# A change to a kernel

A Trainium2 kernel in raw Bass. Each change is traced through the code before it is run; then its result is given, and at the end why.

## The inputs

From the reference program:

~~~python
D_MODEL = 1024
BATCH = 1
SEQ = 256
DEPTH = 2
HEAD_DIM = 64
MOBA_HEADS = D_MODEL // (2 * HEAD_DIM)
MOBA_BLOCK = 256
MOBA_TOPK = 3
NSA_HEADS = D_MODEL // (2 * HEAD_DIM)
NSA_KV_GROUPS = 2
NSA_HEADS_PER_GROUP = NSA_HEADS // NSA_KV_GROUPS
NSA_CMP_BLOCK = 32
NSA_CMP_STRIDE = 16
NSA_CMP_HIDDEN = 256
NSA_SLC_BLOCK = 64
NSA_TOPN = 16
NSA_WINDOW = 512
NSA_FORCE_SCORE = 1e6
FOX_HEADS = D_MODEL // HEAD_DIM
D_FF = 4 * D_MODEL
REL_BUCKETS = 32
REL_MAX_DISTANCE = 1024
QUERY_BLOCK = 128
SEQ_ALIGN = MOBA_BLOCK
RMS_EPS = 1e-5
NEG_INF = -1e30
MOBA_W = MOBA_HEADS * HEAD_DIM
NSA_W = NSA_HEADS * HEAD_DIM
NSA_KV_W = NSA_KV_GROUPS * HEAD_DIM
EVEN_SPLITS = (MOBA_W, MOBA_W, MOBA_W, NSA_W) + (NSA_KV_W,) * 6 + (3 * NSA_HEADS,)
EVEN_IN = sum(EVEN_SPLITS)
FOX_W = FOX_HEADS * HEAD_DIM
ODD_SPLITS = (FOX_W, FOX_W, FOX_W, FOX_HEADS)
ODD_IN = sum(ODD_SPLITS)
N_BIAS_HEADS = MOBA_HEADS + NSA_HEADS
DEPTH_2 = 1
ATTN_HEADS = 8
ATTN_QK_DIM = 32
Q_BLOCK = 128
def setup_inputs(seed=0):
    out = dict(first_inputs(seed))
    for name, value in second_inputs(seed + 1).items():
        if name != "x":
            out[name + "_2"] = value
    return out
def setup_inputs(seed=0):
    import zlib
    import numpy as np
    out = dict(_drawn_inputs(seed))
    spreads = {}
    factors = {'mix_norm': 3.726,
     'cmp_pos_k': 7.781,
     'lambda_q1_2': 8.0,
     'lambda_k1_2': 8.0,
     'lambda_q2_2': 3.782,
     'lambda_k2_2': 34.928,
     'attn_subln_g_2': 2.985,
     'conv_b_2': 3.722,
     'ffn2_post_g_2': 3.587}
    for name, (base, spread) in spreads.items():
        noise = np.random.default_rng([zlib.crc32(name.encode()), seed]).standard_normal(out[name].shape)
        drawn = base * np.exp(spread * noise) if base else spread * noise
        out[name] = __import__('jax').numpy.asarray(drawn.astype(out[name].dtype))
    for name, factor in factors.items():
        out[name] = (out[name] * factor).astype(out[name].dtype)
    return out
~~~

## The kernel

This version passes the check below. Parts that the changes do not touch are left out, as marked.

~~~python
from contextlib import ExitStack
from itertools import groupby
import numpy as np
import concourse.bass as bass
from concourse import mybir
F32 = mybir.dt.float32
F32R = mybir.dt.float32r
BF16 = mybir.dt.bfloat16
ALU = mybir.AluOpType
ACT = mybir.ActivationFunctionType
AX = mybir.AxisListType.X
NEG = -1e30
D = 1024
KT = 8
T = 256
FF = 32
F2 = 22
# ... lines 18 to 23 stand in the diff
    chunks = []
    def cols(name, layer, ntiles, ks, per):
        pieces = []
        for runs in ntiles:
            for k in ks:
                pieces.append([(name, layer, k * 128, c, w) for c, w in runs])
        for i in range(0, len(pieces), per):
            chunks.append([p for q in pieces[i:i + per] for p in q])
    def toks(name, layer, c, w, ks, per):
        for i in range(0, len(ks), per):
            chunks.append([(name, layer, k * 128, c, w) for k in ks[i:i + per]])
    def tiles(c, n):
        return [[(c + 128 * i, 128)] for i in range(n)]
# ... lines 37 to 39 left out
    first = chunks[0]
# ... lines 41 to 46 left out
    for half in range(2):
# ... lines 48 to 62 left out
    def ffn(p):
        pieces = []
        for j in range(F2):
            for name in (p + "_w_gate_2", p + "_w_up_2"):
# ... lines 67 to 73 stand in the diff
    toks("w_in_2", 0, 4096, 16, k8, 8)
    cols("w_in_2", 0, tiles(0, 8), k8, 16)
    toks("w_in_2", 0, 1024, 512, k8, 4)
    half = [("w_out_2", 0, k * 128, n * 128, 128) for k in MIXK for n in range(4)]
# ... lines 78 to 82 left out
def pack(inputs):
    out = []
    for chunk in plan():
        parts = []
# ... lines 87 to 92 left out
        out.append(np.ascontiguousarray(np.concatenate(parts, axis=1)).reshape(-1))
# ... lines 94 to 102 left out
def constants():
# ... lines 104 to 118 left out
    put("ndist", np.concatenate([diag, -(d + 128), diag], axis=1))
    put("valid", np.stack([(i >= 31) * 1.0, np.ones(128)], axis=1))
    dist = 255 - np.arange(512)
    bucket = np.where(dist < 0, 32, sum((dist >= b).astype(int) for b in BOUNDS))
# ... lines 123 to 129 stand in the diff
_at = 0
for _n, _w in VECS:
    VEC_AT[_n] = (_at, _w)
    _at += _w
NVEC = _at
def vectors(inputs):
    def col(a):
        return np.ascontiguousarray(np.asarray(a).reshape(-1, 128).T)
    def row(a):
        return np.broadcast_to(np.asarray(a).reshape(1, -1), (128, np.asarray(a).size))
# ... lines 140 to 142 left out
    conv = np.concatenate([col(inputs["conv_w_2"][0][w])[:, :, None] for w in range(4)], axis=2).reshape(128, 48)
    parts = {
        "mix0": col(inputs["mix_norm"][0]), "mix1": col(inputs["mix_norm"][1]),
        "mlp0": col(inputs["mlp_norm"][0]), "mlp1": col(inputs["mlp_norm"][1]),
# ... lines 147 to 153 stand in the diff
        "ssmg": col(inputs["ssm_norm_g_2"]),
        "bf": row(inputs["odd_b_forget"]), "dtb": row(inputs["dt_bias_2"]), "alog": row(inputs["a_log_2"]),
        "lam": row(np.concatenate([np.asarray(inputs[f"lambda_{n}_2"]).reshape(-1) for n in ("q1", "q2", "k1", "k2")])),
        "posk": col(inputs["cmp_pos_k"][0]), "posv": col(inputs["cmp_pos_v"][0]),
        "w2k": np.concatenate([inputs["cmp_k_w2"][0][:128], inputs["cmp_k_w2"][0][128:]], axis=1),
# ... lines 159 to 165 stand in the diff
class Eng:
    def __init__(self, g, step):
        self.g, self.step, self.n, self.met = g, step, 0, {}
    def wait_ge(self, sem, value):
        if self.met.get(sem.name, 0) < value:
            self.met[sem.name] = value
            self.g.wait_ge(sem, value)
    def wait(self, token):
        if token:
            self.wait_ge(*token)
    def link(self, ins):
        ins.then_inc(self.step, 1)
        self.n += 1
    def settle(self):
        if self.n:
            self.wait_ge(self.step, self.n)
class Gemm:
    def __init__(self, name, kind, nt, nk, per, drain, kmajor=0, after=2, fixed=(), wide=False):
        self.name, self.kind, self.nt, self.nk, self.per = name, kind, nt, nk, per
        self.drain, self.kmajor, self.after, self.fixed = drain, kmajor, after, fixed
        self.blocks, self.events = [], []
        self.bank, self.free, self.end, self.out, self.lows = {}, {}, {}, {}, {}
        self.lowered = name in ("up0", "up1", "gate1", "gate2")
        order = []
        if kind == "cols":
            n0 = 0
            if per == 2 * nk:
                n0 = kmajor or 2
                order += [(n, k, n // 2, 2 * k + n if name == "r" else n % 2 * nk + k) for k in range(nk) for n in range(n0)]
            elif kmajor:
                n0 = kmajor
                order += [(n, k, (k * n0 + n) // per, (k * n0 + n) % per) for k in range(nk) for n in range(n0)]
            elif per == nk:
                order += [(n, k, n, k) for n in range(2) for k in range(nk - 1)]
                order += [(n, nk - 1, n, nk - 1) for n in range(2)]
                n0 = 2
# ... lines 202 to 205 left out
            shared = kmajor if wide else 6 if drain == "pg" else nt
# ... lines 207 to 218 left out
        return next((u for u, tiles in enumerate(self.tiles) if n in tiles), 0)
# ... lines 220 to 223 left out
def gemms():
    return [
# ... lines 226 to 252 left out
        Gemm("xt0", "small", 1, 0, 0, "ev_dve"), Gemm("xt1", "small", 1, 0, 0, "ev_dve"),
        Gemm("xt2", "small", 1, 0, 0, "ev_dve"), Gemm("xt3", "small", 1, 0, 0, "ev_dve"),
        Gemm("cb0", "small", 1, 0, 0, "ev_act"), Gemm("cb1", "small", 1, 0, 0, "ev_act"),
        Gemm("mv", "toks", 512, 8, 4, "ev_act"),
# ... lines 257 to 263 stand in the diff
    drained = {"ev_dve": 0, "ev_act": 0, "h_eo": 0, "h_oo": 0, "pg": 0}
    last = {}
    for G in products:
# ... lines 267 to 270 left out
        for p in range(len(G.tiles)):
# ... lines 272 to 274 left out
            drained[G.drain] += len(G.tiles[p]) if G.drain == "pg" else 1
# ... lines 276 to 285 left out
        for i, (n, k, c, at) in enumerate(G.order):
            left_chunk[c], left_pair[pair(n)] = i, i
        seen = set()
        G.first = chunk
        for i, (n, k, c, at) in enumerate(G.order):
            fresh = c not in seen
# ... lines 292 to 294 left out
            signals = left_chunk[c] == i or left_pair[pair(n)] == i
# ... lines 296 to 304 left out
        at = G.events.index(early[-1])
        late = G.events[at + 1:]
        G.events = [x for x in G.events[:at] if x not in early]
# ... lines 308 to 310 left out
    return [e for _, e in ends]
def stream_no(c, at=0):
# ... lines 313 to 319 stand in the diff
    chunks = plan()
    widths = [sum(p[4] for p in c) for c in chunks]
    starts = np.concatenate([[0], np.cumsum([128 * w for w in widths])]).tolist()
    ctx = ExitStack()
    with ctx:
        S = {n: ctx.enter_context(nc.semaphore("s_" + n)) for n in SEMS}
        products = gemms()
        G = {p.name: p for p in products}
# ... lines 328 to 335 left out
        def place(name, n, dt=F32, at=None):
            size = n * (2 if dt == BF16 else 4)
            if at is None:
                o = top[0]
                top[0] += (size + 31) // 32 * 32
                assert top[0] <= nc.sbuf_usable_end, (name, top[0])
            else:
                o = at[0]
                at[0] += (size + 31) // 32 * 32
                assert at[0] <= at[1], (name, at)
            return nc.alloc_sbuf_tensor_at(name, [128, n], dt, offset=o)
# ... lines 347 to 349 left out
        H = place("h", KT * T)
        x_at = top[0]
        XB = place("xb", 2 * KT * T, F32R)
        XH, XL = XB[:, 0:KT * T], XB[:, KT * T:2 * KT * T]
        ah_at = top[0]
        al_at = ah_at + 4 * FF * T
        AB = place("ab", 2 * FF * T, F32R)
        AH, AL = AB[:, 0:FF * T], AB[:, FF * T:2 * FF * T]
# ... lines 358 to 361 left out
        V = place("vecs", NVEC)
# ... lines 363 to 372 left out
        NM = place("nm", 16)
        SM = place("sm", 16)
        RS = place("rs", 16)
        EPS = place("eps", 2)
# ... lines 377 to 384 left out
        PT = [place(f"pt{i}", 384) for i in range(3)]
        TF = [place(f"tf{i}", 512, at=f_at) for i in range(4)]
        SG = [place(f"sg{i}", T, at=f_at) for i in range(2)]
        TMP = [place(f"tmp{i}", 512) for i in range(2)]
        def mid():
            return [top[0], nc.sbuf_usable_end]
        def over(hi):
            return [ah_at + 1024 * hi, ah_at + 1024 * FF], [al_at + 1024 * hi, al_at + 1024 * FF]
        ra, rl, m = *over(KT), mid()
# ... lines 394 to 409 left out
        ra, rl, m = *over(KT + 4), mid()
        o_q = place("o_q", 8 * T, at=ra)
        o_k = place("o_k", 8 * T, at=rl)
        o_v = [place("o_v0", D, at=ra), place("o_v1", D, at=rl)]
# ... lines 414 to 416 left out
        (ra, rl), m = over(12), mid()
        ra = [ra[0], ah_at + 1024 * (F2 + 2)]
        U = place("m_u", 12 * 259, at=rl)
        m_k = place("m_k", 4 * T, at=rl)
# ... lines 421 to 426 stand in the diff
        m_d = [place(f"m_d{i}", 512, at=xs_at) for i in range(2)]
        m_xdt = [place(f"m_xdt{i}", D, at=[o + 8192, o + 12288]) for i, o in enumerate((ah_at, al_at))]
        m_eb = [place(f"m_eb{i}", 384, at=[o, o + 1536]) for i, o in
                enumerate((ah_at + 1024, ah_at + 2560, al_at + 1024, al_at + 2560))]
        DT, ADT, NA = CQ[:, 0:32], CQ[:, 32:64], CQ[:, 64:96]
# ... lines 432 to 437 stand in the diff
            return C[:, o:o + w]
        def v_(name, i=0, n=None):
            o, w = VEC_AT[name]
            return V[:, o + i:o + i + (w - i if n is None else n)]
# ... lines 442 to 447 left out
        def tile(k):
            return slice(k * T, k * T + T)
# ... lines 450 to 473 left out
        def hi_to(e, c):
            while e.split < min(c + 1, len(chunks)):
# ... lines 476 to 479 left out
                if i >= HLN:
                    e.wait_ge(S["gemm"], end_of[i - HLN])
# ... lines 482 to 508 left out
        def sp_gemm(e, p):
            for kind, i in p.events:
                if kind == "chunk":
                    fetch_to(e, i + 2)
        def act_gemm(e, p, after=None, drain=None, ahead=2, first=None):
            for kind, i in p.events:
                if kind == "chunk":
                    hi_to(e, min(i + 2, p.first + p.chunks - 1 + ahead))
                    if first and i == p.first:
                        first(e)
                elif kind == "after":
                    if after:
                        after(e)
                elif drain:
                    drain(e, i)
        def dve_gemm(e, p, behind, after=None, drain=None, ahead=2, first=None, between=None, tight=0):
            for kind, i in p.events:
                if kind == "chunk":
                    lo_to(e, min(i + 2 - behind, p.first + p.chunks - 1 + ahead))
                    if first and i == p.first:
                        first(e)
                    if between and i > p.first:
                        between(e, i - p.first)
                elif kind == "after":
                    if after:
                        lo_to(e, i + 2 - tight)
                        after(e)
                elif drain:
                    drain(e, i)
        def pe_chunk(e, c, at=0):
            e.wait_ge(S["lo"], stream_no(c, at))
            return WH[c % HLN], WL[c % HLN]
        def pe_cols(e, p, ks, xb, ready, after=None, part=slice(None)):
            x2 = xb[:, :].rearrange("p (a t) -> p a t", a=2)
            xh, xl = x2[:, 0, :], x2[:, 1, :]
            special = p.kmajor or (2 if p.per in (p.nk, 2 * p.nk) else 0)
            done = 0
            def wide(n, k, c, at):
                if k == 0:
                    e.wait(p.free[p.unit(n)])
                e.wait_ge(S["hi"], stream_no(c, at))
                ready(e, ks[k])
                e.g.matmul(two(PS[p.bank[p.unit(n)]][:, :]), WH[c % HLN][:, at * 128:at * 128 + 128],
                           x2[:, :, tile(ks[k])], start=k == 0, stop=False, skip_group_check=True)
            def narrow(n, k, c, at):
                e.wait_ge(S["lo"], stream_no(c, at))
                return e.g.matmul(PS[p.bank[p.unit(n)]][:, 256:512], WL[c % HLN][:, at * 128:at * 128 + 128],
                                  xh[:, tile(ks[k])], start=False, stop=k == p.nk - 1, skip_group_check=True)
            def threefold(n, k, c, at):
                if k == 0:
                    e.wait(p.free[p.unit(n)])
                o = PS[p.bank[p.unit(n)]][:, 256 * (n % 2):256 * (n % 2) + 256]
                wh, wl = pe_chunk(e, c, at)
                ready(e, ks[k])
                sl, cs = slice(at * 128, at * 128 + 128), tile(ks[k])
                pair = n < special
                start = k == 0 and (n % 2 == 0 or not pair)
                e.g.matmul(o, wh[:, sl], xh[:, cs], start=start, stop=False, skip_group_check=pair)
                e.g.matmul(o, wh[:, sl], xl[:, cs], start=False, stop=False, skip_group_check=pair)
                return e.g.matmul(o, wl[:, sl], xh[:, cs], start=False, stop=k == p.nk - 1, skip_group_check=pair)
            for (c, split), blocks in groupby(p.blocks[part], lambda block: (block[2], p.split(block[0]))):
                blocks = list(blocks)
                if split:
                    for n, k, _, at, _, _ in blocks:
                        wide(n, k, c, at)
                for n, k, _, at, _, signals in blocks:
                    ins = (narrow if split else threefold)(n, k, c, at)
                    if signals:
                        ins.then_inc(S["gemm"], 1)
                    if k == p.nk - 1:
                        done += 1
                        if after and done == p.after:
                            after(e)
        def pe_toks(e, p, ready, part=slice(None)):
            w = p.nt
            for _, k, c, at, fresh, signals in p.blocks[part]:
                wh, wl = pe_chunk(e, c, at)
# ... lines 586 to 597 left out
        def pe_narrow(e, p, ready, after=None):
# ... lines 599 to 612 left out
        def x_ready(n):
            def ready(e, k):
                e.wait_ge(S["xl"], x_no(n, k))
            return ready
# ... lines 617 to 650 left out
        def pe_finish(n, free, toks=True):
            def f(e):
                for t in free:
                    e.wait(t)
                e.wait_ge(S["d_c"], 16)
                if n > 4:
                    e.wait_ge(S["ysum"], n - 4)
                else:
                    e.wait_ge(S["acc"], acc_no(n, KT - 1, sums_of(n) - 1))
                o = PS[MISC]
                ins = e.g.matmul(o[:, 0:T], c_("ones1024"), ACC[:, :], start=True, stop=True)
                if sums_of(n) == 2:
                    ins = e.g.matmul(o[:, T:2 * T], c_("ones1024"), ACC2[:, :], start=True, stop=True)
                else:
                    for tb in range(2 if toks else 1):
                        ins = e.g.matmul(o[:, T + tb:T + tb + 1], ACC[:, tb * 128:tb * 128 + 128],
                                         c_("ones1024")[:, 0:1], start=True, stop=True)
                ins.then_inc(S["nrm"], 1)
            return f
# ... lines 670 to 673 left out
        def rsqrt_sums(e, w, eps, no):
            e.wait_ge(S["eps"], 1)
            e.g.activation(RB[:, 0:w], PS[MISC][:, 0:w], ACT.Ln,
                           bias=EPS[:, 0:1] if eps == 1e-5 else EPS[:, 1:2]).then_inc(S["rl"], 1)
# ... lines 678 to 681 left out
        def rsqrt_dve(e, a, b, o, factor=1.0):
            e.link(e.g.tensor_tensor(b, o, o, ALU.mult))
            e.settle()
            e.link(e.g.scalar_tensor_tensor(out=b, in0=b, scalar=-0.5 * factor, in1=a, op0=ALU.mult, op1=ALU.mult))
            e.settle()
            return e.g.scalar_tensor_tensor(out=o, in0=b, scalar=1.5 * factor, in1=o, op0=ALU.add, op1=ALU.mult)
        def norm_width(n, toks):
            return T + 2 if toks else T
        def dve_finish(n, eps, toks=True, then=None):
# ... lines 691 to 701 left out
        def act_finish(n, eps, toks=True):
# ... lines 703 to 713 left out
        def dve_to(p, dst, n, by=None):
            def drain(e, u):
                tiles = p.tiles[u]
# ... lines 717 to 736 left out
        def act_toks(p, dst, lo, n):
            def drain(e, tb):
                e.wait_ge(*p.end[tb])
                e.wait_ge(S["r"], n + 1)
                e.g.activation(dst[tb][:, lo:lo + p.nt], PS[p.bank[tb]][:, 0:p.nt], ACT.Copy,
                               scale=rt(tb)).then_inc(S["ev_act"], 1)
            return drain
        class Attention:
# ... lines 745 to 749 left out
            def pv(self, i):
# ... lines 751 to 769 left out
        def act_exp_biased(e, A, i):
# ... lines 771 to 773 left out
            e.g.activation(p[:, 128:384], p[:, 128:384], ACT.Exp, scale=-1.0, bias=nm(i)[:, 1:2],
                           accum_out=sm(i)[:, 1:2]).then_inc(S["ex"], 1)
# ... lines 776 to 783 left out
        def act_turned(e, A, q):
            j = A.pv(q)
            e.wait_ge(S["tp"], j + 1)
            if j >= 3:
                e.wait_ge(S["pv"], j - 3 + 1)
            e.g.activation(PT[j % 3][:, :], PS[A.turn_bank(q)][:, 0:384], ACT.Copy).then_inc(S["pt"], 1)
# ... lines 790 to 800 left out
        def dve_turned(e, A, q):
            j = A.pv(q)
            e.wait_ge(S["tp"], j + 1)
            if j >= 3:
                e.wait_ge(S["pv"], j - 3 + 1)
# ... lines 806 to 809 left out
        def pool_weigh(e, A, q, no, gate=None):
# ... lines 811 to 815 left out
        def act_out(e, dst, src, pv, base):
            e.wait_ge(S["pv"], pv)
            e.g.activation(AH[:, tile(dst)], src, ACT.Copy).then_inc(S["oh"], 1)
        def dve_out(e, dst, src, base):
            e.wait_ge(S["oh"], base + 1)
            e.g.tensor_tensor(AL[:, tile(dst)], src, f32(AH[:, tile(dst)]), ALU.subtract).then_inc(S["ol"], 1)
# ... lines 822 to 825 left out
        def sp_begin(e):
# ... lines 827 to 829 left out
            for i, s in enumerate(halves):
                e.g.dma_start(RAW[1][:, s], w1[:, s]).then_inc(S[f"v{i}"], 16)
# ... lines 832 to 838 stand in the diff
            e.split = 2
            for k in range(KT):
                if k % 2 == 0:
                    s = quarters[k // 2]
                    e.wait_ge(S[f"q{k // 2}"], 16)
                    e.g.activation(WH[0][:, s], RAW[0][:, s], ACT.Copy).then_inc(S["hi"], 1)
# ... lines 845 to 849 left out
            for i, s in enumerate(halves):
                e.wait_ge(S[f"v{i}"], 16)
                e.g.activation(WH[1][:, s], RAW[1][:, s], ACT.Copy).then_inc(S["hi"], 1)
# ... lines 853 to 865 left out
        def pool_begin(e):
# ... lines 867 to 873 left out
                ins = e.g.tensor_scalar(slopeb[:, h * 128:h * 128 + 128], c_("ident"), 2.0 ** -(h + 1), 0.0, ALU.mult,
                                        ALU.add)
# ... lines 876 to 880 left out
            e.wait_ge(S["d_v"], 16)
            e.g.tensor_tensor(g12[:, :], v_("final"), v_("f1pre"), ALU.mult).then_inc(S["const"], 1)
# ... lines 883 to 923 left out
        def act_even(e):
# ... lines 925 to 941 left out
            row = TMP[1][0:16, 0:384]
# ... lines 943 to 1017 left out
                e.g.tensor_copy(TMP[1][0:16, 0:384], PS[3][0:16, 0:384]).then_inc(S["row"], 1)
# ... lines 1019 to 1094 left out
                    e.g.tensor_copy(e_ptc[1][:, :], PS[0][:, 256:512]).then_inc(S["ptc"], 1)
# ... lines 1096 to 1248 left out
            def ready(e, k):
                e.wait_ge(S["ol"], base + k + 1)
# ... lines 1251 to 1343 left out
            def ready(e, k):
                e.wait_ge(S["al"], a_no(l, k // 2))
# ... lines 1346 to 1462 left out
        def pe_odd(e):
# ... lines 1464 to 1476 left out
            for i in range(A.n + 4):
# ... lines 1478 to 1481 left out
                if 0 <= i - 3 < A.n:
                    if i - 3 < 2:
                        e.wait(G["odd"].free.get(A.turn_bank(i - 3)))
                    pe_turn(e, A, i - 3)
                q = i - 5
                if i % 2 and 0 <= q < A.n:
                    d = q // 2
                    b = d % 2
                    if d < 2:
                        e.wait(G["odd"].free.get(b))
                    else:
                        e.wait_ge(S["ol"], 8 + d - 2 + 1)
# ... lines 1494 to 1497 left out
                    for s, v, c in ((slice(0, 256), 0, slice(0, 256)), (slice(128, 256), 1, slice(256, 384))):
                        for x in range(2):
                            ins = e.g.matmul(PS[b][64 * x:64 * x + 64, s], o_v[v][:, 64 * (q + x):64 * (q + x) + 64],
                                             pts[x][:, c], start=v == 0, stop=v == 1)
                            if v:
                                ins.then_inc(S["pv"], 1)
                pe_begun(e, G["oo"], 8, {14: (0, 1), 16: (2, 3), 18: (4, 5)}.get(i, ()))
            pe_cols(e, G["oo"], range(8), AB, o_ready(8), part=slice(12, None))
        def pe_odd_scores(e, h):
# ... lines 1507 to 1512 left out
            if h == 2:
                e.wait(G["odd"].free.get(2))
# ... lines 1515 to 1522 left out
            for x in range(2):
                for at in (0, 256):
                    ins = e.g.matmul(ps[x][:, at:at + 128], identb[:, :], maskqb[:, :], start=False, stop=at == 256,
# ... lines 1526 to 1533 stand in the diff
            return f - 1 if f == 1 else 2
        def act_ffn(e, f):
            p, n = G[f"gate{f}"], 4 if f == 1 else 6
            def turn(j):
                e.wait_ge(S["gp"], f_no(f, j))
                e.g.activation(AH[:, tile(j)], TF[j % 4][:, 0:T], ACT.Copy).then_inc(S["fah"], 1)
            def silu(j):
# ... lines 1541 to 1543 left out
                e.g.activation(SG[j % 2][:, :], TF[j % 4][:, 0:T], ACT.Silu).then_inc(S["gs"], 1)
            def drain(e, u):
                i = p.tiles[u][-1]
                j = i // 2
                if p.split(i):
                    if j >= 4:
                        e.wait_ge(S["fal"], f_no(f, j - 4))
                    act_low(e, p, u, TF[j % 4][:, i % 2 * T:i % 2 * T + T])
                if j and p.tiles[u][0] % 2 == 0:
# ... lines 1553 to 1558 stand in the diff
            def rest(e):
                turn(F2 - 2)
                turn(F2 - 1)
            def combined(e):
                e.wait_ge(S["ra"], 1)
                rsqrt_act(e, RT[:, 0:T], RB[:, 0:T]).then_inc(S["ry"], 1)
# ... lines 1565 to 1578 stand in the diff
                e.wait_ge(S["fah"], f_no(f, j))
                e.g.tensor_tensor(AL[:, tile(j)], TF[j % 4][:, 0:T], f32(AH[:, tile(j)]), ALU.subtract).then_inc(S["fal"], 1)
            def drain(e, u):
# ... lines 1582 to 1592 left out
                else:
                    src = PS[p.bank[u]][:, :]
                    e.wait_ge(*p.end[u])
# ... lines 1596 to 1603 left out
                if f == 1 and 0 <= k < KT:
                    if k == 0:
                        e.settle()
                        e.wait_ge(S["sq"], sq_no(4, KT - 1, 1))
                    e.g.scalar_tensor_tensor(out=H[:, tile(k)], in0=H[:, tile(k)], scalar=v_("final", k, 1), in1=RB2[:, :],
                                             op0=ALU.mult, op1=ALU.mult).then_inc(S["y1"], 1)
            def rest(e):
                turn(F2 - 2)
                turn(F2 - 1)
            if f == 1:
                def after(e):
                    o = PS[MISC]
                    e.wait_ge(S["nrm"], 5)
# ... lines 1617 to 1619 left out
                    e.g.tensor_scalar(TMP[0][:, 0:T], o[:, 0:T], 1e-5, None, ALU.add).then_inc(S["ra2"], 1)
                    e.settle()
                    a, b = RT[:, 0:T], RT[:, T + 2:2 * T + 2]
                    e.g.tensor_scalar(a, SQ[:, 0:T], 0.0, None, ALU.add).then_inc(S["ra"], 1)
                    e.wait_ge(S["ry"], 5)
                    rsqrt_dve(e, a, b, RB[:, 0:T]).then_inc(S["r"], 1)
# ... lines 1626 to 1643 stand in the diff
                e.wait_ge(S["psa"], 3 * at + pair + 1)
                if pair:
                    e.settle()
                    e.link(e.g.tensor_tensor(ACC[:, :], ACC[:, :], q[:, 0:T], ALU.add))
                    e.settle()
                    e.g.tensor_tensor(ACC[:, :], ACC[:, :], q[:, T:2 * T], ALU.add).then_inc(S["psb"], 1)
                    e.wait_ge(S["psb"], 3 * at + pair + 1)
                else:
                    e.g.tensor_tensor(ACC[:, :], q[:, 0:T], q[:, T:2 * T], ALU.add).then_inc(S["psb"], 1)
# ... lines 1653 to 1665 stand in the diff
                e.wait_ge(*p.end[pair])
                ps = PS[p.bank[pair]]
                if pair < 3:
                    if pair == 2:
                        e.wait_ge(S["psb"], 3 * at + 1)
                    e.g.activation(TMP[pair % 2][:, :], ps[:, :], ACT.Square).then_inc(S["psa"], 1)
                else:
                    x = slice(0, T) if pair == 3 else slice(T, 2 * T)
                    e.g.activation(SQ[:, x], ps[:, x], ACT.Square).then_inc(S["pss"], 1)
            act_gemm(e, p, drain=squares, first=first)
            e.wait_ge(S["pmm"], at + 1)
            rsqrt_sums(e, T, 1e-6, ln_no(at=at)).then_inc(S["py"], 1)
        def act_new_tiles(e, at, n):
            for k in range(KT):
                e.wait(post_token(at, k))
                act_split(e, n, k)
            for pair in range(4):
                s = slice(pair * 512, pair * 512 + 512)
# ... lines 1684 to 1690 stand in the diff
                                         op1=ALU.mult).then_inc(S["pg"], 1)
            def add(k):
                e.wait_ge(S["pg"], KT * at + k + 1)
                e.g.tensor_tensor(H[:, tile(k)], H[:, tile(k)], Y[:, tile(k)], ALU.add).then_inc(S["pn_v"], 1)
            e.wait_ge(S["rl"], ln_no(at=at))
            e.link(e.g.tensor_scalar(a, PS[MISC][:, 0:T], 1e-6, None, ALU.add))
# ... lines 1697 to 1708 stand in the diff
            for k in range(1, KT):
                if k + 1 < KT:
                    scale(k + 1)
                add(k)
                dve_split(e, 5 + at, k - 1)
            dve_split(e, 5 + at, KT - 1)
            e.wait_ge(S["ysq"], 4 * at + 4)
            e.link(e.g.tensor_tensor(Y[:, 0:1024], Y[:, 0:1024], Y[:, 1024:2048], ALU.add))
            e.settle()
            e.link(e.g.tensor_tensor(Y[:, 0:512], Y[:, 0:512], Y[:, 512:1024], ALU.add))
            e.settle()
            e.g.tensor_tensor(ACC[:, :], Y[:, 0:256], Y[:, 256:512], ALU.add).then_inc(S["ysum"], 1)
        def pe_post(e, p, at, free):
            o = PS[MISC]
            for t in free:
                e.wait(t)
            e.wait_ge(S["psq"], at + 1)
# ... lines 1726 to 1733 stand in the diff
            o = PS[to.bank[0]]
            e.wait(to.free[0])
# ... lines 1736 to 1746 stand in the diff
        ROUNDS = 13
        MIXED = MIXK
        NORMS = [("grp", 0), ("sub", 0), ("sub", 1), ("grp", 1), ("sub", 2), ("sub", 3)]
# ... lines 1750 to 1765 left out
        def act_mixer(e):
            def silu_u(pair):
                for f in (2 * pair, 2 * pair + 1):
                    e.wait_ge(S["cvd"], f + 1)
                    e.g.activation(uv[:, f, 3:259], TF[f % 4][:, 0:T], ACT.Silu).then_inc(S["cts"], 1)
            def drain_u(e, slot):
# ... lines 1772 to 1774 left out
                if 0 <= pair < 6:
                    e.wait(G["mu"].out[pair])
                    e.wait_ge(S["zero"], 3)
                    for f in (2 * pair, 2 * pair + 1):
                        if f >= 4:
                            e.wait_ge(S["cts"], f - 4 + 1)
                        e.g.activation(TF[f % 4][:, 0:T], uv[:, f, 0:T], ACT.Identity, scale=v_("convw", 4 * f, 1),
                                       bias=v_("convb", f, 1)).then_inc(S["cva"], 1)
# ... lines 1783 to 1793 left out
            def act_decay(e, p):
                for x in range(2):
# ... lines 1796 to 1801 left out
                    e.g.activation(m[:, 256:384], PS[DB[x]][:, 256:384], ACT.Exp,
                                   bias=NA[:, 16 + h:17 + h]).then_inc(S["sx"], 1)
# ... lines 1804 to 1831 left out
            for i in range(ROUNDS):
                for j in (2 * i, 2 * i + 1):
                    if j < A.n:
# ... lines 1835 to 1839 left out
                        e.g.activation(p[:, 128:384], PS[b][:, 128:384], ACT.Exp, bias=nm(j)[:, 1:2],
                                       accum_out=sm(j)[:, 1:2]).then_inc(S["ex"], 1)
# ... lines 1842 to 1862 left out
                    e.g.activation(m_oa[:, tile(s)], PS[OB][:, 0:256], ACT.Copy).then_inc(S["oa"], 1)
# ... lines 1864 to 1911 left out
                        ins = e.g.tensor_scalar(d, c_("ident"), rs(2 * i)[:, tb:tb + 1], 1.0, ALU.mult, ALU.mult)
# ... lines 1913 to 1930 left out
                        ins = e.g.scalar_tensor_tensor(out=c, in0=uv[:, f, w:w + T], scalar=v_("convw", 4 * f + w, 1), in1=c,
                                                       op0=ALU.mult, op1=ALU.add)
# ... lines 1933 to 1993 left out
            e.link(e.g.tensor_scalar(SMALL[:, 180:181], v_("subln"), 1.0 - LAMBDA_INIT, None, ALU.mult))
# ... lines 1995 to 2118 left out
            def ready(e, k):
                e.wait_ge(S["ml"], mixed_no(k))
# ... lines 2121 to 2240 left out
        def _(g):
# ... lines 2242 to 2252 left out
        def _(g):
# ... lines 2254 to 2265 left out
        def _(g):
# ... lines 2267 to 2276 left out
        def _(g):
# ... lines 2278 to 2287 left out
        def _(g):
# ... lines 2289 to 2296 left out
def kernel(**inputs):
    import concourse.bacc as bacc
    from concourse.bass_utils import run_bass_kernel_spmd as run
    ins = {k: np.asarray(v) for k, v in inputs.items()}
# ... lines 2301 to 2303 left out
    aps = {n: nc.dram_tensor(n, a.shape, F32, kind="ExternalInput").ap() for n, a in arrays.items()}
    scratch = nc.dram_tensor("scratch", (16, 16 * 385), F32, kind="Internal").ap()
# ... lines 2306 to 2310 stand in the diff
~~~

## The check

Each version is built for the chip and then run in the instruction-level simulator with its race detector on. The run must end, and the outputs must be finite and agree with the reference within bounds. A version can fail by a data race, a semaphore race, a deadlock, NaN or inf, wrong values, a read of memory that it has not written, or a refusal by the build. The simulator fills memory that was never written with NaN and refuses most reads of bytes that still belong to an earlier tile.

## Change 1, to the kernel above

~~~diff
--- before.py
+++ after.py
@@ -18,6 +18,7 @@
 RAWN = 3
 HLN = 3
 CH = 2048
+TURNS = (13, 21, 29, 37)
 MIXK = [4, 5, 6, 7, 0, 1, 8, 9, 2, 10, 11, 3]
 BOUNDS = [1, 2, 3, 4, 5, 6, 7, 8, 9, 10, 11, 12, 13, 14, 15, 16, 21, 27, 35, 46, 59, 77, 99, 128, 166, 216]
 def plan():
@@ -67,7 +68,11 @@
                 pieces += [(name, 0, k * 128, j * 128, 128) for k in k8]
         for i in range(0, len(pieces), 16):
             chunks.append(pieces[i:i + 16])
-        cols(p + "_w_down_2", 0, tiles(0, 8), range(F2), 11)
+        if p == "ffn1":
+            cols(p + "_w_down_2", 0, tiles(0, 8), range(F2), 11)
+        else:
+            toks(p + "_w_down_2", 0, 0, 512, range(F2), 4)
+            toks(p + "_w_down_2", 0, 512, 512, range(F2), 4)
     ffn("ffn1")
     cols("w_in_2", 0, tiles(2560, 12), k8, 16)
     cols("w_in_2", 0, tiles(1536, 8), k8, 16)
@@ -123,7 +128,7 @@
     put("onehot", (np.arange(33)[:, None] == bucket[None, :]) * 1.0)
     return c
 VECS = [("mix0", 8), ("mix1", 8), ("mlp0", 8), ("mlp1", 8), ("final", 8), ("f1pre", 8), ("f1post", 8),
-        ("mixpre", 8), ("mixpost", 8), ("f2pre", 8), ("f2post", 8), ("subln", 1), ("convw", 48), ("convb", 12),
+        ("mixpre", 8), ("mixpost", 8), ("f2pre", 8), ("subln", 1), ("convw", 48), ("convb", 12),
         ("dskip", 8), ("ssmg", 8), ("bf", 16), ("dtb", 16), ("alog", 16), ("lam", 128), ("posk", 16), ("posv", 16),
         ("w2k", 128), ("w2v", 128), ("table", 16)]
 VEC_AT = {}
@@ -147,7 +152,6 @@
         "final": col(inputs["final_norm"]), "f1pre": col(inputs["ffn1_pre_g_2"]),
         "f1post": col(inputs["ffn1_post_g_2"]), "mixpre": col(inputs["mix_pre_g_2"]),
         "mixpost": col(inputs["mix_post_g_2"]), "f2pre": col(inputs["ffn2_pre_g_2"]),
-        "f2post": col(inputs["ffn2_post_g_2"]),
         "subln": np.concatenate([inputs["attn_subln_g_2"][0]] * 2)[:, None],
         "convw": conv, "convb": col(inputs["conv_b_2"]),
         "dskip": col(np.repeat(np.asarray(inputs["d_skip_2"]).reshape(-1), 64)),
@@ -159,7 +163,7 @@
         "w2v": np.concatenate([inputs["cmp_v_w2"][0][:128], inputs["cmp_v_w2"][0][128:]], axis=1),
         "table": table,
     }
-    return np.ascontiguousarray(np.concatenate([parts[n] for n, _ in VECS], axis=1))
+    return np.ascontiguousarray(np.concatenate([parts[n] for n, _ in VECS] + [row(inputs["ffn2_post_g_2"])], axis=1))
 RING = (0, 1, 2, 5, 6)
 MISC = 7
 LAMBDA_INIT = 0.8 - 0.6
@@ -257,7 +261,7 @@
         Gemm("mixer", "attention", 0, 0, 0, ""),
         Gemm("mo", "cols", 8, 12, 16, "pg", kmajor=4, fixed=(3, 4, 0, 1, 2)),
         Gemm("gate2", "cols", 2 * F2, 8, 16, "ev_dve", kmajor=4, after=6, fixed=(5, 6, 0, 1, 2, 3, 4), wide=True),
-        Gemm("ffn2", "cols", 8, F2, 11, "pg"),
+        Gemm("fo0", "toks", 512, F2, 4, "ev_act"), Gemm("fo1", "toks", 512, F2, 4, "ev_act"),
     ]
 def count(products, S, after):
     ends, chunk, done, ring, lows = [], 0, 0, 0, 0
@@ -313,7 +317,7 @@
     return 1 + at // 4 if c == 0 else 5 + at // 8 if c == 1 else 5 + c
 SEMS = ("dga dgp iw smv er ct0 ct1 gated iv ptd rl eps psa psb pss pr ysq ysum acc adt ah al blk blkh blkl bt0 bt1 const cq cts cum cva cvd cz d_c d_out d_scr d_v ea "
         "ev_act ev_dve rel low ex fah fal gemm gp gq gs gz h_down0 h_down1 h_eo h_oo hi lam_a lam_d lf lo mh ml mx na "
-        "nb_a nb_m nb_y nrm oa oh ol om pa pce pcm pcs pct pcx pg pmm pn_p pn_v psq pt ptc pv py q0 q1 q2 q3 r ra "
+        "d_row ht_a ht_p z0 z1 s0 s1 pre fl fy fr o_v o_p fo nb_a nb_m nb_y nrm oa oh ol om pa pce pcm pcs pct pcx pg pmm pn_v psq pt ptc pv py q0 q1 q2 q3 r ra "
         "ra2 row rq ry ry2 sbq sc sd smu sp_a sp_e sp_l sp_u spl sq sqr step_act step_dve step_pool sx sy "
         "table tp v0 v1 w0 w1 w2 wt x0 x1 x2 x3 xh xl y1 yd yn zero zs").split()
 def build(nc, wstream, cdram, vdram, xdram, scratch, out):
@@ -421,6 +425,7 @@
         m_cbt = place("m_cbt", 2 * 384, at=rl)
         m_zs = place("m_zs", 8 * T, at=ra)
         m_q = place("m_q", 4 * T, at=ra)
+        GR = place("g_row", D, at=mid())
         m_v = [place(f"m_v{i}", 512, at=m) for i in range(2)]
         xs_at = [x_at, x_at + 16384]
         m_oa = place("m_oa", 4 * T, at=xs_at)
@@ -432,6 +437,7 @@
         LAM = CQ[:, 128:136]
         uv = U[:, :].rearrange("p (f t) -> p f t", t=259)
         Y = nc.alloc_sbuf_tensor_at("y", [128, KT * T], F32, offset=ah_at + 1024 * (F2 + 2))
+        HT = nc.alloc_sbuf_tensor_at("ht", [128, 2 * D], F32, offset=ah_at + 1024 * (F2 + 2))
         PS = [ctx.enter_context(nc.psum_tensor(f"ps{i}", [128, 512], F32)) for i in range(8)]
         def c_(name):
             o, w = CONST_AT[name]
@@ -832,7 +838,7 @@
             fetch_to(e, 2)
             e.g.dma_start(C[:, :], cdram).then_inc(S["d_c"], 16)
         def act_begin(e):
-            e.g.dma_start(V[:, :], vdram).then_inc(S["d_v"], 16)
+            e.g.dma_start(V[:, :], vdram[:, 0:NVEC]).then_inc(S["d_v"], 16)
             for i, s in enumerate(quarters):
                 e.g.dma_start(H[:, s], xdram[:, s]).then_inc(S[f"x{i}"], 16)
             e.g.preload_act_table_set("natural_log_exp_and_others")
@@ -1526,8 +1532,12 @@
                                      skip_group_check=True)
                 ins.then_inc(S["sc"], 1)
         def sp_ffn(e, f):
+            if f == 2:
+                e.wait_ge(S["pv"], 48)
+                e.g.dma_start(GR[:, :], vdram[:, NVEC:NVEC + D]).then_inc(S["d_row"], 16)
             sp_gemm(e, G[f"gate{f}"])
-            sp_gemm(e, G[f"ffn{f}"])
+            for name in ("ffn1",) if f == 1 else ("fo0", "fo1"):
+                sp_gemm(e, G[name])
         def f_no(f, j):
             return F2 * (f - 1) + j + 1
         def p_no(f):
@@ -1553,6 +1563,10 @@
                     silu(j - 1)
                 if j > 1 and i % 2:
                     turn(j - 2)
+                if f == 2 and i in TURNS:
+                    g = TURNS.index(i)
+                    e.wait_ge(S["ht_p"], g + 1)
+                    e.g.activation(HT[:, g * 512:g * 512 + 512], PS[MISC][:, :], ACT.Copy).then_inc(S["ht_a"], 1)
                 if i == 2 * F2 - 1:
                     silu(j)
                     e.g.preload_act_table_set("natural_log_exp_and_others")
@@ -1565,14 +1579,19 @@
                 e.wait_ge(S["ra2"], 1)
                 rsqrt_act(e, TMP[0][:, 0:T], RB2[:, :]).then_inc(S["ry2"], 1)
             act_gemm(e, p, after=combined if f == 1 else act_finish(n, 1e-6, toks=False), drain=drain)
-            act_post(e, G[f"ffn{f}"], p_no(f), rest)
             if f == 1:
+                act_post(e, G["ffn1"], p_no(f), rest)
                 act_new_tiles(e, 0, 5)
+            else:
+                act_last(e, rest)
         def pool_ffn(e, f):
             for j in range(F2):
                 e.wait_ge(S["gs"], f_no(f, j))
                 e.g.tensor_tensor(TF[j % 4][:, 0:T], SG[j % 2][:, :], TF[j % 4][:, T:2 * T], ALU.mult).then_inc(S["gp"], 1)
-            pool_post(e, G[f"ffn{f}"], p_no(f))
+            if f == 1:
+                pool_post(e, G["ffn1"], p_no(f))
+            else:
+                pool_last(e)
         def dve_ffn(e, f):
             p, n = G[f"gate{f}"], 4 if f == 1 else 6
             def turn(j):
@@ -1626,18 +1645,122 @@
             else:
                 after = dve_finish(6, 1e-6, toks=False)
             dve_gemm(e, p, 1, after=after, drain=drain)
-            dve_gemm(e, G[f"ffn{f}"], 1, first=rest)
             if f == 1:
+                dve_gemm(e, G["ffn1"], 1, first=rest)
                 lo_to(e, G["mu"].first + 1)
-            dve_post(e, G[f"ffn{f}"], p_no(f), 0.5)
+                dve_post(e, G["ffn1"], p_no(f), 0.5)
+            else:
+                dve_last(e, rest)
         def pe_ffn(e, f):
             n = 4 if f == 1 else 6
             free = [(S["r"], 4)] if f == 1 else [(S["pr"], 2)]
             def ready(e, k):
                 e.wait_ge(S["fal"], f_no(f, k))
-            pe_cols(e, G[f"gate{f}"], range(8), XB, x_ready(n), after=pe_finish(n, free, toks=False))
-            pe_cols(e, G[f"ffn{f}"], range(F2), AB, ready)
-            pe_post(e, G[f"ffn{f}"], p_no(f), [(S["ra2"], 1)] if f == 1 else [(S["r"], 7)])
+            finish = pe_finish(n, free, toks=False)
+            if f == 1:
+                pe_cols(e, G["gate1"], range(8), XB, x_ready(n), after=finish)
+                pe_cols(e, G["ffn1"], range(F2), AB, ready)
+                pe_post(e, G["ffn1"], p_no(f), [(S["ra2"], 1)])
+                return
+            at = 0
+            for g, n0 in enumerate(TURNS):
+                pe_cols(e, G["gate2"], range(8), XB, x_ready(n), after=finish if g == 0 else None,
+                        part=slice(at, 8 * (n0 - 1)))
+                at = 8 * (n0 - 1)
+                pe_residual(e, g)
+            pe_cols(e, G["gate2"], range(8), XB, x_ready(n), part=slice(at, None))
+            pe_last(e, ready)
+        def pe_residual(e, g):
+            tb, half = g // 2, g % 2
+            if g:
+                e.wait_ge(S["ht_a"], g)
+            else:
+                e.wait_ge(S["r"], 7)
+            for x in range(4):
+                s = (4 * half + x) * T + tb * 128
+                ins = e.g.transpose(PS[MISC][:, x * 128:x * 128 + 128], H[:, s:s + 128], c_("ident"))
+            ins.then_inc(S["ht_p"], 1)
+        def pe_last(e, ready):
+            def thirds(p, k, c, at, tb):
+                wh, wl = pe_chunk(e, c, at)
+                ready(e, k)
+                if k == 0:
+                    e.wait(p.free[tb])
+                o, s, w = PS[p.bank[tb]][:, :], slice(k * T + tb * 128, k * T + tb * 128 + 128), slice(at * 512, at * 512 + 512)
+                e.g.matmul(o, AH[:, s], wh[:, w], start=k == 0, stop=False)
+                e.g.matmul(o, AL[:, s], wh[:, w], start=False, stop=False)
+                return e.g.matmul(o, AH[:, s], wl[:, w], start=False, stop=k == F2 - 1)
+            for half in range(2):
+                p = G[f"fo{half}"]
+                final = p.blocks[20:] if half else []
+                for _, k, c, at, fresh, signals in p.blocks[:22 - len(final)]:
+                    for tb in range(2):
+                        ins = thirds(p, k, c, at, tb)
+                    if signals:
+                        ins.then_inc(S["gemm"], 1)
+                for tb in range(2) if final else ():
+                    for _, k, c, at, fresh, signals in final:
+                        ins = thirds(p, k, c, at, tb)
+                        if k == F2 - 1:
+                            ins.then_inc(S["gemm" if tb else "fo"], 1)
+        def z(half, tb):
+            return TF[2 * half + tb][:, :]
+        def ended(half, tb):
+            return (S["fo"], 1) if half and tb == 0 else G[f"fo{half}"].end[tb]
+        def act_last(e, rest):
+            def square(half, tb):
+                e.wait_ge(*ended(half, tb))
+                e.g.activation(TMP[tb][:, :], PS[G[f"fo{half}"].bank[tb]][:, :], ACT.Square,
+                               accum_out=SM[:, 2 * half + tb:2 * half + tb + 1]).then_inc(S[f"s{half}"], 1)
+            act_gemm(e, G["fo0"], drain=lambda e, tb: square(0, tb), first=rest)
+            act_gemm(e, G["fo1"], ahead=0)
+            e.wait_ge(S["pre"], 1)
+            for tb in range(2):
+                square(1, tb)
+                e.wait_ge(S["s1"], tb + 1)
+                e.g.activation(RS[:, tb:tb + 1], SM[:, 2 + tb:3 + tb], ACT.Ln, scale=1.0 / D,
+                               bias=NM[:, tb:tb + 1]).then_inc(S["fl"], 1)
+                e.wait_ge(S["fl"], tb + 1)
+                e.g.activation(RS[:, tb:tb + 1], RS[:, tb:tb + 1], ACT.Exp, scale=-0.5).then_inc(S["fy"], 1)
+            e.wait_ge(S["o_v"], 2)
+            e.g.dma_start(out[:, D + 512:2 * D], HT[:, D + 512:2 * D]).then_inc(S["d_out"], 16)
+        def pool_last(e):
+            e.wait_ge(S["fr"], 1)
+            e.wait_ge(S["z0"], 1)
+            e.link(e.g.tensor_scalar(z(0, 0), z(0, 0), RS[:, 0:1], 1.0, ALU.mult, ALU.mult))
+            e.settle()
+            e.g.tensor_tensor(HT[:, 0:512], z(0, 0), HT[:, 0:512], ALU.add).then_inc(S["o_p"], 1)
+        def dve_last(e, rest):
+            def gained(half, tb):
+                e.wait_ge(*ended(half, tb))
+                e.wait_ge(S["d_row"], 16)
+                e.g.tensor_tensor(z(half, tb), PS[G[f"fo{half}"].bank[tb]][:, :], GR[:, half * 512:half * 512 + 512],
+                                  ALU.mult).then_inc(S[f"z{half}"], 1)
+            def factor(tb):
+                a, b, o = NM[:, 4 + tb:5 + tb], NM[:, 8 + tb:9 + tb], RS[:, tb:tb + 1]
+                e.wait_ge(S["s1"], tb + 1)
+                e.link(e.g.scalar_tensor_tensor(out=a, in0=SM[:, 2 + tb:3 + tb], scalar=1.0 / D, in1=NM[:, tb:tb + 1],
+                                                op0=ALU.mult, op1=ALU.add))
+                e.wait_ge(S["fy"], tb + 1)
+                rsqrt_dve(e, a, b, o, 0.5).then_inc(S["fr"], 1)
+                e.wait_ge(S["fr"], tb + 1)
+            def summed(half, tb):
+                at = tb * D + half * 512
+                e.wait_ge(S[f"z{half}"], tb + 1)
+                e.wait_ge(S["ht_a"], 4)
+                e.g.scalar_tensor_tensor(out=HT[:, at:at + 512], in0=z(half, tb), scalar=RS[:, tb:tb + 1],
+                                         in1=HT[:, at:at + 512], op0=ALU.mult, op1=ALU.add).then_inc(S["o_v"], 1)
+            dve_gemm(e, G["fo0"], 1, first=rest, drain=lambda e, tb: gained(0, tb))
+            e.wait_ge(S["s0"], 2)
+            e.g.tensor_scalar(NM[:, 0:2], SM[:, 0:2], 1.0 / D, 1e-6, ALU.mult, ALU.add).then_inc(S["pre"], 1)
+            dve_gemm(e, G["fo1"], 0, ahead=0)
+            gained(1, 0)
+            factor(0)
+            summed(1, 0)
+            gained(1, 1)
+            factor(1)
+            summed(1, 1)
+            summed(0, 1)
         def pool_post(e, p, at):
             for pair in range(3):
                 q = TMP[pair % 2]
@@ -1653,13 +1776,7 @@
                     e.wait_ge(S["psb"], 3 * at + pair + 1)
             e.wait_ge(S["pss"], 2 * at + 1)
             e.g.tensor_tensor(ACC[:, :], ACC[:, :], SQ[:, 0:T], ALU.add).then_inc(S["psq"], 1)
-            if at == 2:
-                for k in range(1, KT, 2):
-                    e.wait_ge(S["pg"], KT * at + k + 1)
-                    e.g.tensor_tensor(H[:, tile(k)], H[:, tile(k)], Y[:, tile(k)], ALU.add).then_inc(S["pn_p"], 1)
         def post_token(at, k):
-            if at == 2:
-                return (S["pn_p"], k // 2 + 1) if k % 2 else (S["pn_v"], 2 * KT + k // 2 + 1)
             return S["pn_v"], KT * at + k + 1
         def act_post(e, p, at, first=None):
             def squares(e, pair):
@@ -1684,7 +1801,7 @@
                 e.g.activation(Y[:, s], H[:, s], ACT.Square).then_inc(S["ysq"], 1)
         def dve_post(e, p, at, factor):
             a, b = RT[:, 0:T], RT[:, T + 2:2 * T + 2]
-            gname = ("f1post", "mixpost", "f2post")[at]
+            gname = ("f1post", "mixpost")[at]
             def scale(k):
                 e.g.scalar_tensor_tensor(out=Y[:, tile(k)], in0=PS[p.bank[p.unit(k)]][:, T * (k % 2):T * (k % 2) + T],
                                          scalar=v_(gname, k, 1), in1=RB[:, 0:T], op0=ALU.mult,
@@ -1697,12 +1814,6 @@
             e.wait_ge(S["py"], at + 1)
             rsqrt_dve(e, a, b, RB[:, 0:T], factor).then_inc(S["pr"], 1)
             e.wait_ge(S["pr"], at + 1)
-            if at == 2:
-                for k in range(0, KT, 2):
-                    scale(k)
-                    scale(k + 1)
-                    add(k)
-                return
             scale(0)
             add(0)
             scale(1)
@@ -1726,8 +1837,7 @@
             e.g.matmul(o[:, 0:T], c_("ones1024"), ACC[:, :], start=True, stop=False)
             e.wait_ge(S["pss"], 2 * at + 2)
             e.g.matmul(o[:, 0:T], c_("ones1024"), SQ[:, T:2 * T], start=False, stop=True).then_inc(S["pmm"], 1)
-            if at < 2:
-                pe_idle(e, p, at)
+            pe_idle(e, p, at)
         def pe_idle(e, p, at):
             wh, _ = pe_chunk(e, p.first + p.chunks)
             to = G["mu" if at == 0 else "gate2"]
@@ -1736,11 +1846,12 @@
             for i in range(36):
                 e.g.matmul(o[:, 0:T], wh[:, 0:128], AH[:, tile(i % 8)], start=True, stop=True)
         def sp_end(e):
-            for k in range(1, KT, 2):
-                e.wait(post_token(2, k - 1))
-                e.wait(post_token(2, k))
-                s = slice((k - 1) * T, (k + 1) * T)
-                e.g.dma_start(out[:, s], H[:, s]).then_inc(S["d_out"], 16)
+            e.wait_ge(S["o_v"], 1)
+            e.g.dma_start(out[:, 512:D], HT[:, 512:D]).then_inc(S["d_out"], 16)
+            e.wait_ge(S["o_p"], 1)
+            e.g.dma_start(out[:, 0:512], HT[:, 0:512]).then_inc(S["d_out"], 16)
+            e.wait_ge(S["o_v"], 3)
+            e.g.dma_start(out[:, D:D + 512], HT[:, D:D + 512]).then_inc(S["d_out"], 16)
             e.wait_ge(S["d_out"], 64)
         MIX = Attention(40, 16, (MISC, 2), (5,), 40, every=2)
         OB, YB, NB, DB = 0, 1, 6, (3, 4)
@@ -2306,5 +2417,5 @@
     out = nc.dram_tensor("out", (128, KT * T), F32, kind="ExternalOutput").ap()
     build(nc, aps["wstream"], aps["consts"], aps["vecs"], aps["xt"], scratch, out)
     r = run(nc, [arrays], core_ids=[0])
-    y = np.asarray(r.results[0]["out"]).reshape(128, KT, T)
-    return np.ascontiguousarray(y.transpose(2, 1, 0)).reshape(1, T, D)
+    y = np.asarray(r.results[0]["out"]).reshape(128, 2, D)
+    return np.ascontiguousarray(y.transpose(1, 0, 2)).reshape(1, T, D)
~~~

### Trace

1. The diff, hunk by hunk.
- `TURNS = (13, 21, 29, 37)`: the gate2 tiles at which residual turns are drained.
- `plan`: the ffn2 down weights become two `toks` streams of width 512, 4 k per chunk, 6 chunks each.
- `VECS` and `vectors`: `f2post` is dropped, and a broadcast row of D columns is appended after NVEC.
- `gemms`: `ffn2` becomes `fo0` and `fo1` (toks, nt 512, drain `ev_act`).
- `SEMS`: adds d_row, ht_a, ht_p, z0, z1, s0, s1, pre, fl, fy, fr, o_v, o_p, fo; drops pn_p.
- `GR` is placed at `mid()`; `HT` [128, 2048] is placed at Y's offset.
- The V load is cut to `0:NVEC`; `sp_ffn` loads GR after `pv` 48.
- The `act_ffn` drain copies PS[MISC] to HT.
- `pe_residual`, `pe_last`, `act_last`, `pool_last` and `dve_last` are new, on PS[p.bank[tb]], TF, TMP, SM, NM, RS, HT.
- The `at == 2` branches are removed; `sp_end` and the host reshape change.

2. Weight stream. The width per chunk is 4 × 512 = 2048 = CH. The 22 k give chunks of 4, 4, 4, 4, 4, 2. `p.blocks[20:]` is k = 20, 21, the last chunk, at = 0, 1, so `w` covers columns 0:1024. For half 1 the first loop runs `blocks[:20]`. The final loop increments `fo` once (tb 0) and `gemm` once (tb 1, k 21), which is the one signal the last block owes. The `gemm` count is preserved.

3. GR. Does the DMA overwrite live bytes? `mid()` gives a fresh range starting at `top[0]`, and `m_v` (2 × 2048 bytes, `at=m`) starts at the same address, so GR's 4096 bytes lie over both `m_v` tiles. The DMA waits `pv` 48. `MIX = Attention(40, 16, ..., 40, every=2)` suggests a base of 40 plus 16/2 = 8 products, which is 48. The `pv` method is left out, so this is not confirmed. The readers wait `d_row` 16, the full count of its single DMA.

4. Residual turns on PE. The parts end at blocks 96, 160, 224, 288, which are tiles 12, 20, 28, 36. In each `pe_cols` call `done` restarts at 0; `finish` is passed only for g = 0, and 12 tiles exceed `after=6`, so `nrm` fires. `pe_residual(0)` waits `r` 7, the same wait that guarded MISC in the removed `pe_post` call. g = 1..3 wait `ht_a` g, so PE rewrites bank 7 only after ACT's copy. ACT waits `ht_p` g+1 before reading. ACT's drain at i = 13 needs only PE work issued after block 96 plus the transposes before it, so no cycle appears. The layout `HT[:, g*512:]` with g = 2·tb + half equals `tb*D + half*512` in `summed`. The transposes are fp32 into fp32 PSUM, four in one bank; H is final by `x_ready`.

5. HT over Y. HT spans k-tiles 24..31 of AH, outside the tiles 0..21 that `turn` writes. Y's last reader is DVE's `ysum` add. PE's `finish` waits `ysum` 2 before the transposes, and ACT waits `ht_p`. That chain orders the overwrite.

6. fo0 drains on two engines. ACT's `square(0, tb)` does `e.wait_ge(*ended(half, tb))`, then reads `PS[G["fo0"].bank[tb]][:, :]` and increments `s0`. DVE's `gained(0, tb)` does the same `e.wait_ge(*ended(half, tb))` and `d_row` 16, then reads `PS[...bank[tb]][:, :]` and increments `z0`. Does anything order these two reads of one bank?
- `square` waits only on `ended`, a PE token, and never on `z0`.
- `gained` waits only on PE and the DMA. DVE's `e.wait_ge(S["s0"], 2)` comes after both `gained(0, ·)` calls.
- In `act_gemm` and `dve_gemm` the drain is called with no further wait; earlier `lo_to` and `hi_to` work concerns weight chunks and precedes the squares.

Both engines are released by the same `gemm` value and read all 128 partitions of the same bank. The Trainium skill, "PSUM — Partial Sum Buffer", states that ScalarE reading with VectorE reading on one bank × quadrant raises the collision error, reads against reads included, and that readers get wrong data. The pair is unordered.

7. fo1 drains. ACT runs `pre` 1, then `square(1, 0)` after `fo` 1. DVE issues `pre`, then `dve_gemm`, then `gained(1, 0)` after `fo` 1. The `s1` wait sits in `factor(0)`, after `gained(1, 0)`. Both engines have been idle waiting on `fo` 1, so they start on bank `fo1.bank[0]` together. For tb 1, `square(1, 1)` follows only ACT's own `fl`/`fy` chain, and `gained(1, 1)` follows `fy` 1, which precedes `square(1, 1)`. Again no edge joins the two reads. All four banks carry the conflict, fo0 tb 0 first. The printed passing code orders such pairs: `dve_out` waits `oh` before reading `src`, and `dve_post` waits `rl` before reading PS[MISC].

8. Bank release. The `fo` gemms are counted as `ev_act` drains, yet `square` increments `s0`/`s1`, never `ev_act`. Could `p.free[tb]` of fo1 name an `ev_act` value that is never reached? With `RING = (0, 1, 2, 5, 6)`, fo1 can take banks distinct from fo0's, last used by gate2, whose tokens are `ev_dve`. The allocation lines are left out, so no hang follows from the printed text.

9. Small tiles. `SM[:, 0:4]` is written by `accum_out`; DVE reads 0:2 after `s0` 2 and column 2+tb after `s1`. `NM[:, 0:2]` is written before `pre`, and ACT waits on it. In `factor`, `a` is linked, and the `settle` in `rsqrt_dve` covers it before use. RS passes ACT → `fy` → DVE → `fr`; Pool waits `fr` 1. `TMP[tb]` is rewritten by `square(1, tb)` after `pre`, which follows `s0` 2. The mean is (s0 + s1)/D + 1e-6, with factor 0.5 as before.

10. TF as z. `gained(0, 0)` overwrites TF[0] after PE finished fo0, which waited `fal` for k = 21; `fal` follows `fah`, `gp` and `gs`. All gate2 readers are done by then.

11. Stores. `o_v` 1, 2, 3 come from DVE in order: columns 512:1024, 1536:2048, 1024:1536. SP waits 1 and 3, ACT waits 2, and Pool's part goes by `o_p` 1. Pool's read of HT follows `fr` 1, behind PE's wait `ht_a` 3. Four DMAs give 64 on `d_out`, and only the total is awaited. The counts agree.

12. Weighing. The shapes, layout, counts and SBUF hand-offs close on printed lines, with steps 3 and 8 resting partly on omitted code. The one fault on printed lines is the unordered ScalarE/VectorE read of one PSUM bank in `square` and `gained`; the missing edge exists on every schedule and is met first at fo0 tb 0, ahead of any numeric comparison. The forecast is a PSUM bank conflict reported as a data race.

Verdict before the run: it fails with a data race (chance of passing: 22 in 100).

### Result

The version failed with a data race.

~~~text
PsumBankConflict: PSUM bank conflict (core 0): DVE READ(ps6) and the earlier Activation READ(ps6) both use PSUM bank 6, partitions 0-31, and nothing orders them: the earlier instruction is Activation instruction #967 and engine DVE is only synchronized with Activation instructions through #965.
Prior Instruction I-3289 : ACT Activation wait:S[s_gemm]>=303 out=[dt.float32@tmp0_97_set:[[512, 128], [1, 512]], dt.float32@sm_75_set:[[16, 128], [1, 1]]] in=[dt.float32@ps6_set:[[512, 128], [1, 512]], 0, 1, 0] func=ActivationFunctionType.Square  update:S[s_s0]++1
Current Instruction I-5644 : DVE TensorTensor wait:S[s_d_row]>=16 out=[dt.float32@tf0_91_set:[[512, 128], [1, 512]]] in=[dt.float32@ps6_set:[[512, 128], [1, 512]], dt.float32@g_row_131_set:[[1024, 128], [1, 512]]] op=AluOpType.mult  update:S[s_z0]++1
~~~

## Trying a fix

Step 6 found this fault: I-3289 is `square(0, 0)` and I-5644 is `gained(0, 0)`, both reading ps6. DVE's own wait is `s_d_row` 16, and it knows Activation only through #965, not #967. Step 7 names the same slip on fo1. Each `gained` has to wait for its own square's count.

~~~diff
--- before.py
+++ after.py
@@ -1735,4 +1735,5 @@
                 e.wait_ge(*ended(half, tb))
                 e.wait_ge(S["d_row"], 16)
+                e.wait_ge(S[f"s{half}"], tb + 1)
                 e.g.tensor_tensor(z(half, tb), PS[G[f"fo{half}"].bank[tb]][:, :], GR[:, half * 512:half * 512 + 512],
                                   ALU.mult).then_inc(S[f"z{half}"], 1)
~~~

The squares of each half run in tb order and alone raise `s0` and `s1`, so `tb + 1` puts DVE's read after ACT's on all four banks. No square waits for its own `gained`: `square(1, 0)` needs `pre`, which needs only both fo0 squares, and the `fy` chain needs no DVE result after that. A cycle is therefore unlikely. The risk left is a later fault in the omitted allocation lines or in the output hand-offs, hidden so far. Chance of passing: 84 in 100.

The patched version passed the check.

The run confirms that the added wait closes the bank conflict and that no hang, second fault or wrong value follows in the simulator; the patched version was not run on a chip. It cures the fault, on fo1's banks as well as on fo0's. What it gives up is the overlap of the two reads of one bank, which the rule forbids anyway. The rest of the change stays in place. One sentence of the try is too narrow: `pre` does not need only the fo0 squares, since DVE's program order also puts it behind both `gained(0, ·)` calls, which wait on PE's tokens and `d_row`. Neither call waits for a later square, so no cycle follows from it.

## Why change 1 failed

The rule comes from the Trainium skill, "PSUM — Partial Sum Buffer": ScalarE and VectorE may not access one bank × quadrant at once, reads against reads included. A shared wait on PE's token orders each reader after the matmul, not one reader after the other.

Before the change, `dve_post` waited `rl`, and ACT raised `rl` in `rsqrt_sums` after its squares, so DVE's `scale` read the banks later.

A chip can meet this fault: by that page, overlapping reads raise `PSUM_COLLISION` (status 1004) and mostly return wrong data.

The trace in hindsight. Steps 6 and 7 decided it; both findings hold, for fo0 and for fo1.

Step 4 is false in "ACT's drain at i = 13 needs only PE work issued after block 96 plus the transposes before it": the transposes do cover the copy's wait on `ht_p` 1, but the drain also waits on Pool (`gp`, in `turn(j - 2)`) and, where `p.split(i)` holds, on DVE (`fal`). Step 7 overstates in "`square(1, 1)` follows only ACT's own `fl`/`fy` chain": that call also waits on the PE token `ended(1, 1)`. The step's finding that no edge joins the two reads stands.

Steps 3 and 8 rested on left-out lines (`pv` 48, bank allocation). The patched version leaves both unchanged, which settles them for the simulator: no overwrite of live `m_v` bytes was reported, and no hang on `ev_act`.

To carry over. When a change lets two different engines among TensorE, ScalarE and VectorE access one PSUM bank × quadrant, two reads and disjoint columns included, check that a chain of waits, direct or through other engines, puts the completion of one access before the start of the other. A shared wait on the matmul's token does not order two readers.
